# A change to a kernel

A Trainium2 kernel in Tile. Each change is traced through the code before it is run; then its result is given, and at the end why.

## The inputs

From the reference program:

~~~python
D_MODEL = 2048
BATCH = 1
SEQ = 512
DEPTH = 2
DEC_BATCH = 8
DEC_SEQ = 16
PAST_LEN = 256
CHUNK = 64
N_A = DEPTH // 2
N_B = DEPTH - N_A
EXPAND_A = 2
E_A = EXPAND_A * D_MODEL
POOL_WINDOWS = (2, 4, 8, 16)
N_POOL_GROUPS = len(POOL_WINDOWS)
G_A = E_A // N_POOL_GROUPS
POOL_PAD = max(POOL_WINDOWS) - 1
N_HEADS = 16
HEAD_DIM = D_MODEL // N_HEADS
W_B = N_HEADS * HEAD_DIM
Q_BLOCK = 128
EPS = 1e-6
F_BIAS_MEAN = 3.0
kernel_name = 'yoco_pool_fox_streaming_step'
_drawn_inputs = setup_inputs
def setup_inputs(seed: int = 0) -> dict:
    key = jax.random.key(seed)
    ks = jax.random.split(key, 20)
    f32 = jnp.float32
    nrm = lambda k, s: jax.random.normal(k, s, f32)
    return {
        'x_prompt': nrm(ks[0], (BATCH, SEQ, D_MODEL)),
        'x_sample': nrm(ks[1], (DEC_BATCH, DEC_SEQ, D_MODEL)),
        'cache_k': nrm(ks[2], (DEC_BATCH, PAST_LEN, N_HEADS, HEAD_DIM)),
        'cache_v': nrm(ks[3], (DEC_BATCH, PAST_LEN, N_HEADS, HEAD_DIM)),
        'cache_logf': jax.nn.log_sigmoid(F_BIAS_MEAN + nrm(ks[4], (DEC_BATCH, PAST_LEN, N_HEADS))),
        'state_pool': nrm(ks[5], (N_A, DEC_BATCH, POOL_PAD, E_A)),
        'norm_a': 1.0 + 0.02 * nrm(ks[6], (N_A, D_MODEL)),
        'w_in_a': nrm(ks[7], (N_A, D_MODEL, 2 * E_A)) * D_MODEL ** -0.5,
        'w_grp_a': nrm(ks[8], (N_A, N_POOL_GROUPS, G_A, G_A)) * G_A ** -0.5,
        'scale_a': 1.0 + 0.02 * nrm(ks[9], (N_A, E_A)),
        'w_out_a': nrm(ks[10], (N_A, E_A, D_MODEL)) * E_A ** -0.5,
        'norm_kv': 1.0 + 0.02 * nrm(ks[11], (D_MODEL,)),
        'w_kv': nrm(ks[12], (D_MODEL, 2 * W_B + N_HEADS)) * D_MODEL ** -0.5,
        'b_f': F_BIAS_MEAN + 0.1 * nrm(ks[13], (N_HEADS,)),
        'norm_b': 1.0 + 0.02 * nrm(ks[14], (N_B, D_MODEL)),
        'w_in_b': nrm(ks[15], (N_B, D_MODEL, 2 * W_B)) * D_MODEL ** -0.5,
        'w_out_b': nrm(ks[16], (N_B, W_B, D_MODEL)) * W_B ** -0.5,
        'norm_f': 1.0 + 0.02 * nrm(ks[17], (D_MODEL,)),
    }
def setup_inputs(seed=0):
    import zlib
    import numpy as np
    out = dict(_drawn_inputs(seed))
    spreads = {}
    factors = {'cache_logf': 8.6,
     'norm_a': 2.772,
     'scale_a': 5.918,
     'norm_kv': 2.903,
     'norm_b': 8.0,
     'norm_f': 7.971}
    for name, (base, spread) in spreads.items():
        noise = np.random.default_rng([zlib.crc32(name.encode()), seed]).standard_normal(out[name].shape)
        drawn = base * np.exp(spread * noise) if base else spread * noise
        out[name] = __import__('jax').numpy.asarray(drawn.astype(out[name].dtype))
    for name, factor in factors.items():
        out[name] = (out[name] * factor).astype(out[name].dtype)
    return out
~~~

## The kernel

This version passes the check below. Parts that the changes do not touch are left out, as marked.

~~~python
import numpy as np
from contextlib import ExitStack
import concourse.bass as bass
import concourse.tile as tile
from concourse import mybir
from concourse._compat import with_exitstack
from concourse.masks import make_identity
F32 = mybir.dt.float32
F32R = mybir.dt.float32r
AF = mybir.ActivationFunctionType
ALU = mybir.AluOpType
AX = mybir.AxisListType
PSUM = bass.MemoryType.PSUM
DRAM = bass.MemoryType.DRAM
P = 128
D = 2048
KT = D // P
NP = 512
NB = 8
NI = 16
NS = NB * NI
NT = NP + NS
TT = NT // P
HALF = NT // 2
E_A = 4096
G_A = 1024
PAST = 256
H = 16
PAD = 15
EPS = 1e-6
NEG = -1.0e30
SEG = PAD + NI
UW = PAD + NP + NB * SEG
@with_exitstack
def tile_yoco_step(ctx, tc, i, o):
    nc = tc.nc
    dma = nc.sync.dma_start
    store = nc.sync.dma_start
    const = ctx.enter_context(tc.tile_pool(name="const", bufs=1))
    big = ctx.enter_context(tc.tile_pool(name="big", bufs=1))
    wp = ctx.enter_context(tc.tile_pool(name="wp", bufs=1))
    dram = ctx.enter_context(tc.tile_pool(name="dram", bufs=1, space=DRAM))
    def csel(t, view, pattern, op, fill, base, cm):
        nc.gpsimd.affine_select(out=view, in_=view, pattern=pattern, compare_op=op, fill=fill, base=base,
                                channel_multiplier=cm)
    def newton_rsqrt(pool, v, r, shape, tag):
        a = pool.tile(shape, F32, tag=tag, name=tag)
        nc.scalar.activation(a, v, AF.Sqrt)
        nc.vector.reciprocal(r, a)
        nc.vector.tensor_tensor(a, r, r, op=ALU.mult)
        nc.vector.tensor_tensor(a, a, v, op=ALU.mult)
        nc.vector.tensor_scalar(a, a, -0.5, 1.5, op0=ALU.mult, op1=ALU.add)
# ... lines 53 to 60 stand in the diff
    cols = const.tile([P, 80], F32, name="cols")
    na_c, sc_c, nkv_c, nb_c = cols[:, 0:16], cols[:, 16:48], cols[:, 48:64], cols[:, 64:80]
    R = const.tile([P, NT], F32, name="R")
    ps = ctx.enter_context(tc.tile_pool(name="ps", bufs=1, space=PSUM))
    def split(hi, lo, x):
        nc.scalar.activation(hi, x, AF.Copy)
        nc.vector.tensor_tensor(lo, x, hi.bitcast(F32), op=ALU.subtract)
    def wchunk(src, nk, nn, scale=None):
        raw = wp.tile([P, nk, nn], F32, tag="raw", name="raw", bufs=4)
        dma(raw, src)
        if scale is not None:
            nc.vector.tensor_tensor(raw, raw, scale.unsqueeze(2).to_broadcast([P, nk, nn]), op=ALU.mult)
        hi = wp.tile([P, nk, nn], F32R, tag="whi", name="whi", bufs=3)
        lo = wp.tile([P, nk, nn], F32R, tag="wlo", name="wlo", bufs=3)
        split(hi, lo, raw)
        return hi, lo
    def mm3(acc_, wh, wl, xh, xl, first, last):
# ... lines 78 to 89 stand in the diff
    woutb = i["w_out_b"][0].rearrange("(kt p) n -> p kt n", p=P)
    wout = i["w_out_a"][0].rearrange("(kt p) n -> p kt n", p=P)
# ... lines 92 to 97 stand in the diff
            count[0] += 1
            if count[0] % 3 == 0:
                return psa.tile([P, 2, 512], F32, tag="mmx", name="mmx")
            return ps.tile([P, 2, 512], F32, tag="mm", name="mm", bufs=2)
        def load_rows(names, c0):
            rows = pa.tile([96, P], F32, tag="s0", name="rows")
            r0 = 0
            for nm in names:
                v = i[nm] if len(i[nm].shape) == 1 else i[nm][0]
                n = v.shape[0] // P
                dma(rows[r0 : r0 + n, :], v.rearrange("(r c) -> r c", c=P))
                r0 += n
            pc = tbank()
            transpose(pc[:, :r0], rows[:r0, :], r0)
            nc.vector.tensor_copy(cols[:, c0 : c0 + r0], pc[:, :r0])
        xq = [pa.tile([P, 4, TT, 256], F32, tag=t, name="xq") for t in ("dh", "dl")]
        ssq = pa.tile([P, TT, 2], F32, tag="mh", name="ssq", bufs=2)
        def load_eighth(e):
            x = xq[e // 4][:, e % 4]
            cs = slice(e * 256, (e + 1) * 256)
            dma(x[:, 4, :], i["x_sample"].rearrange("b s d -> (b s) d")[:, cs])
# ... lines 119 to 148 stand in the diff
            rs = pa.tile([P, TT], F32, tag="s1", name="rs")
            newton_rsqrt(pa, v, rs, [P, TT], "nr")
            for t in range(TT):
                dg = pa.tile([P, P], F32, tag="us", name="dg")
                nc.vector.tensor_scalar_mul(dg, ident, rs[:, t : t + 1])
# ... lines 154 to 164 stand in the diff
                        kk = 2 * c + k
# ... lines 166 to 195 stand in the diff
                    e0 = 2 * sh - 1
                    nc.vector.tensor_tensor(nx[:, e0:], cur[:, e0:], cur[:, e0 - sh : UW - sh], op=ALU.add)
                    cur, sh = nx, sh * 2
                dd = pa.tile([P, NT], F32, tag="tmp", name="dd")
                nc.vector.tensor_tensor(dd[:, : w - 1], cur[:, PAD : PAD + w - 1], inv[:, : w - 1], op=ALU.mult)
                nc.vector.tensor_tensor(dd[:, : w - 1], dd[:, : w - 1], ub[:, PAD : PAD + w - 1], op=ALU.subtract)
                nc.vector.scalar_tensor_tensor(dd[:, w - 1 : NP], cur[:, PAD + w - 1 : PAD + NP], 1.0 / w,
                                               ub[:, PAD + w - 1 : PAD + NP], op0=ALU.mult, op1=ALU.subtract)
                cseg = cur[:, PAD + NP :].rearrange("p (b s) -> p b s", s=SEG)
# ... lines 205 to 223 stand in the diff
            sg = pa.tile([P, 2, NT], F32, tag="sg", name="sg")
            for b in range(2):
                nc.vector.tensor_tensor(halves(sg[:, b, :]), pp[b][:, :, :HALF], halves(R), op=ALU.mult)
                nc.scalar.activation(sg[:, b, :], sg[:, b, :], AF.Silu)
            return sg
        def y_pair(g, p, sg):
            wg = i["w_grp_a"][0, g].rearrange("(kt p) n -> p kt n", p=P)
            pp = gemm_pair(wg[:, :, p * 2 * P : (p + 1) * 2 * P], 8, lambda k: (d8[0][:, k, :], d8[1][:, k, :]))
            mh = pa.tile([P, 2, NT], F32R, tag="mh", name="mh", bufs=2)
            ml = pa.tile([P, 2, NT], F32R, tag="ml", name="ml", bufs=2)
            for b in range(2):
                t = sg[:, b, :]
                e = g * 8 + p * 2 + b
                nc.vector.scalar_tensor_tensor(halves(t), pp[b][:, :, :HALF], sc_c[:, e : e + 1], halves(t), op0=ALU.mult,
                                               op1=ALU.mult)
                split(mh[:, b, :], ml[:, b, :], t)
            return mh, ml
        def out_pairs(g, p, m, after=None):
            k0 = g * 8 + p * 2
            for c in range(8):
                pp = gemm_pair(wout[:, k0 : k0 + 4, c * 2 * P : (c + 1) * 2 * P], 4,
                               lambda k: (m[k // 2][0][:, k % 2, :], m[k // 2][1][:, k % 2, :]))
                for b in range(2):
                    a = halves(acc[:, 2 * c + b, :])
                    nc.vector.tensor_tensor(a, pp[b][:, :, :HALF], a, op=ALU.add)
# ... lines 249 to 266 stand in the diff
            m = []
            for p in range(4):
                sg = gate_pair(g, p)
                if p == 2:
                    out_pairs(g, 0, m)
                    m = []
                m.append(y_pair(g, p, sg))
            pend = (g, 2, m)
        xh = big.tile([P, KT, NT], F32R, tag="xh", name="xh2")
        xl = big.tile([P, KT, NT], F32R, tag="xl", name="xl2")
        sq = pa.tile([P, NT], F32, tag="s0", name="sq")
        def after(k):
            split(xh[:, k, :], xl[:, k, :], acc[:, k, :])
            s = pa.tile([P, NT], F32, tag="tmp", name="sqk")
            if k == 0:
                nc.scalar.activation(sq, acc[:, k, :], AF.Square)
            else:
                nc.scalar.activation(s, acc[:, k, :], AF.Square)
# ... lines 285 to 296 stand in the diff
        psb = ctx2.enter_context(tc.tile_pool(name="psb", bufs=1, space=PSUM))
        Fq = pb.tile([P, 4, H], F32, name="Fq")
        FqS = pb.tile([P, 2, H], F32, name="FqS")
# ... lines 300 to 325 stand in the diff
                transpose(a[:, j * P : (j + 1) * P], t[:, j * P : (j + 1) * P])
            nc.scalar.activation(n[:, :4, :].rearrange("p t d -> p (t d)"), a, AF.Copy)
            yield
            b = tbank()
            transpose(b[:, :P], t[:, NP:NT])
# ... lines 331 to 338 stand in the diff
            kl = pb.tile([P, NP], F32R, tag="kl", name="kl")
            split(kh, kl, kt[:, :NP])
            return kt, kh, kl
        def v_block(h, kt):
            kn = pb.tile([P, TT, P], F32, tag="kn", name="kn")
            pp = proj(wkv, D + h * P, nkv_c, natural(kt, kn, o["k_prompt"], o["k_sample"], h))
            vt = pb.tile([P, NT], F32, tag="vt", name="vt")
            nc.vector.tensor_tensor(halves(vt), pp[:, :, :HALF], halves(R), op=ALU.mult)
            return vt
        def v_rows(h, vt, v):
            vn = pb.tile([P, TT, P], F32, tag="vn", name="vn")
            yield from natural(vt, vn, o["v_prompt"], o["v_sample"], h)
            vh = pb.tile([P, 3, P], F32R, tag="vh", name="vh")
            vl = pb.tile([P, 3, P], F32R, tag="vl", name="vl")
            split(vh, vl, vn[:, :3, :])
            v.extend((vn, vh, vl))
        def stream_rows(pi):
            for t in range(TT):
                for q in range(4):
                    a = tbank()
                    for j in range(4):
                        transpose(a[:, j * P : (j + 1) * P], acc[:, 4 * q + j, t * P : (t + 1) * P])
                    xr = pi.tile([P, 512], F32, tag="xr", name="xr", bufs=3)
                    nc.scalar.activation(xr, a, AF.Copy)
# ... lines 363 to 368 stand in the diff
            btri = pi.tile([P, NB, NI], F32, name="btri")
            nc.gpsimd.memset(btri, 1.0)
            csel(btri, btri, [[16, NB], [1, NI]], ALU.is_ge, 0.0, 0, -1)
            csel(btri, btri, [[-16, NB], [0, NI]], ALU.is_ge, 0.0, 0, 1)
            bm = pi.tile([P, NB], F32, name="bm")
            nc.gpsimd.memset(bm, 1.0)
            csel(bm, bm, [[-16, NB]], ALU.is_ge, 0.0, 0, 1)
            csel(bm, bm, [[16, NB]], ALU.is_ge, 0.0, 15, -1)
            sel2 = pi.tile([P, 2, 4, 32], F32, name="sel2")
            nc.gpsimd.memset(sel2, 0.0)
            csel(sel2, sel2[:, :, :, :NI], [[-64, 2], [-16, 4], [-1, NI]], ALU.not_equal, 1.0, 0, 1)
            cl = pi.tile([P, 2, NB, H], F32, name="cl")
            for kb in range(2):
                dma(cl[:, kb], i["cache_logf"][:, kb * P : (kb + 1) * P, :].rearrange("b p h -> p b h"))
            cl0, cl1 = (cl[:, kb].rearrange("p b h -> p (b h)") for kb in range(2))
            pcf = tbank()
            nc.tensor.matmul(pcf[:, :P], tri, cl0, start=True, stop=True)
            nc.tensor.matmul(pcf[:, P : 2 * P], ones, cl0, start=True, stop=False)
            nc.tensor.matmul(pcf[:, P : 2 * P], tri, cl1, start=False, stop=True)
            nc.tensor.matmul(pcf[:, 2 * P : 3 * P], ones, cl0, start=True, stop=False)
            nc.tensor.matmul(pcf[:, 2 * P : 3 * P], ones, cl1, start=False, stop=True)
            fc = pi.tile([P, 2, P], F32, name="fc")
            nc.vector.tensor_copy(fc, pcf[:, : 2 * P].rearrange("p (k n) -> p k n", n=P))
            tot = pi.tile([P, NB, H], F32, name="tot")
            nc.vector.tensor_tensor(tot, pcf[:, 2 * P : 3 * P].rearrange("p (b h) -> p b h", h=H),
                                    bm.unsqueeze(2).to_broadcast([P, NB, H]), op=ALU.mult)
            tots = pi.tile([P, H], F32, name="tots")
            nc.vector.tensor_reduce(tots, tot.rearrange("p b h -> p h b"), axis=AX.X, op=ALU.add)
            yield
            pft = tbank()
            for kb in range(2):
                transpose(pft[:, kb * P : (kb + 1) * P], fc[:, kb, :])
            fcs = pi.tile([P, PAST], F32, name="fcs")
            nc.vector.tensor_copy(fcs, pft[:, :PAST])
            dma(scC, fcs)
            yield
            pl = ps.tile([P, 2, 512], F32, tag="mm", name="pl", bufs=2)
            for k in range(KT):
                q = k % 4
                for n in range(2):
                    nc.tensor.matmul(pl[32 * q : 32 * q + 32, n, :HALF], wr[:, k, :], acc[:, k, n * HALF : (n + 1) * HALF],
                                     start=(k < 4), stop=(k >= 12))
            lt = pi.tile([P, NT], F32, name="lt")
            nc.vector.tensor_tensor(halves(lt), pl[:, :, :HALF], halves(R), op=ALU.mult)
            sel = pi.tile([P, H], F32, name="sel")
# ... lines 414 to 416 left out
            yield
            pz = tbank()
            for t in range(TT):
                nc.tensor.matmul(pz[:, t * H : (t + 1) * H], lt[:, t * P : (t + 1) * P], sel, start=True, stop=True)
            bf = pi.tile([P, H], F32, name="bf")
            dma(bf, i["b_f"].partition_broadcast(P))
            NZ = TT * H
            z = pi.tile([P, NZ], F32, name="z")
            nc.vector.tensor_tensor(z.rearrange("p (t h) -> p t h", h=H), pz[:, :NZ].rearrange("p (t h) -> p t h", h=H),
                                    bf.unsqueeze(1).to_broadcast([P, TT, H]), op=ALU.add)
# ... lines 427 to 471 left out
            pq = tbank()
# ... lines 473 to 480 left out
        pk = ctx2.enter_context(tc.tile_pool(name="pk", bufs=1))
# ... lines 482 to 493 left out
        def q_block(h, also=None):
            qt = pk.tile([P, NP], F32, tag="qt", name="qt")
            qs = qss[h % 2]
            pp = proj(winb, h * P, nb_c, also)
            sc = float(P) ** -0.5
            nc.vector.scalar_tensor_tensor(qt[:, :HALF], pp[:, 0, :HALF], sc, R[:, :HALF], op0=ALU.mult, op1=ALU.mult)
            nc.vector.scalar_tensor_tensor(qt[:, HALF:], pp[:, 1, : NP - HALF], sc, R[:, HALF:NP], op0=ALU.mult,
                                           op1=ALU.mult)
            nc.vector.scalar_tensor_tensor(qs[:, :, :NI], pp[:, 1, NP - HALF : HALF].rearrange("p (b s) -> p b s", s=NI), sc,
                                           R[:, NP:].rearrange("p (b s) -> p b s", s=NI), op0=ALU.mult, op1=ALU.mult)
            qh = pk.tile([P, NP], F32R, tag="qh", name="qh")
            ql = pk.tile([P, NP], F32R, tag="ql", name="ql")
            split(qh, ql, qt)
            return qt, qh, ql, qs.rearrange("p b s -> p (b s)")
        def gate_block(h, also=None):
            sg = pb.tile([P, NT], F32, tag="vt", name="sgb")
            pp = proj(winb, D + h * P, nb_c, also)
            nc.vector.tensor_tensor(halves(sg), pp[:, :, :HALF], halves(R), op=ALU.mult)
            nc.scalar.activation(sg, sg, AF.Silu)
            if h == H - 1:
                while work:
                    tick()
            nc.vector.tensor_tensor(og[:, h, :], og[:, h, :], sg, op=ALU.mult)
        def load_sums(h):
            fk = pk.tile([P, NP], F32, tag="fk", name="fk")
            dma(fk, scP[h].partition_broadcast(P))
            fs = pk.tile([P, 2, PAST + NS], F32, tag="fs", name="fs")
            for q in range(4):
                dma(fs[32 * q : 32 * q + 32, :, :PAST],
                    scC.rearrange("(g q h) k -> q h g k", g=2, q=4)[q, h].partition_broadcast(32))
            for g in range(2):
                dma(fs[:, g, PAST:], scN[h].partition_broadcast(P))
            return fk, fs
        def load_keys(h):
            kc = pk.tile([P, 2 * NB, P], F32, tag="kc", name="kc")
            dma(kc, i["cache_k"][:, :, h, :].rearrange("b (k p) d -> p (b k) d", p=P))
            return kc
        def load_values(h):
            vc = pk.tile([P, 2 * NB, P], F32, tag="vc", name="vc")
            dma(vc, i["cache_v"][:, :, h, :].rearrange("b (k p) d -> p (b k) d", p=P))
            return vc
        def attn(h, kt, kh, kl, v, q_, fk, fs, kc, vc):
# ... lines 536 to 553 left out
            def new(t):
# ... lines 555 to 569 left out
                rw = pk.tile([P, 1], F32, tag="rw", name="rw", bufs=2)
                nc.scalar.activation(s, s, AF.Exp, bias=mx, accum_out=rw)
                nc.vector.reciprocal(rw, rw)
                nc.vector.tensor_scalar_mul(s, s, rw)
            def turn_new(t):
                kw = (t + 1) * P
                ts = slice(t * P, kw)
                a = tbank()
                for j in range(t + 1):
                    transpose(a[:, j * P : (j + 1) * P], pr[t][:, j * P : (j + 1) * P])
                n = min(t + 1, 3)
                av = a[:, : n * P].rearrange("p (j q) -> p j q", q=P)
                nc.scalar.activation(pth[:, :n, ts], av, AF.Copy)
                nc.vector.tensor_tensor(ptl[:, :n, ts], av, pth[:, :n, ts].bitcast(F32), op=ALU.subtract)
                if t == 3:
                    nc.scalar.activation(pt3, a[:, 3 * P :], AF.Copy)
            kct = pk.tile([P, NB * P], F32, tag="kct", name="kct")
            turn_keys(kct, 0, 0)
            if h:
                yield
            turn_keys(kct, 0, 1)
            yield
            while not q_:
                yield
            qt, qh, ql, qsf = q_
            s2 = pk2.tile([P, 2, PAST + NS], F32, tag="s2", name="s2")
            pr = [pk2.tile([P, (t + 1) * P], F32, tag=f"p{t}", name="pr") for t in range(4)]
            running(kct, 0)
            new(0)
            yield
            kct = pk.tile([P, NB * P], F32, tag="kct", name="kct")
            turn_keys(kct, 1, 0)
            yield
            turn_keys(kct, 1, 1)
            yield
            new(1)
            yield
            running(kct, 1)
            nc.vector.tensor_tensor(s2[:, :, PAST:], s2[:, :, PAST:], smf, op=ALU.add)
            mx = pk.tile([P, 2], F32, tag="mx2", name="mx2", bufs=2)
            nc.vector.tensor_reduce(mx, s2, axis=AX.X, op=ALU.max, negate=True)
            rw = pk.tile([P, 2], F32, tag="rw2", name="rw2", bufs=2)
            for g in range(2):
                nc.scalar.activation(s2[:, g, :], s2[:, g, :], AF.Exp, bias=mx[:, g : g + 1], accum_out=rw[:, g : g + 1])
# ... lines 614 to 616 left out
            yield
            new(2)
            yield
            new(3)
            yield
            pth = pk2.tile([P, 3, NP], F32R, tag="pth", name="pth")
            ptl = pk2.tile([P, 3, NP], F32R, tag="ptl", name="ptl")
            turn_new(0)
            turn_new(1)
# ... lines 626 to 639 stand in the diff
            po = psb.tile([P, 512], F32, tag="s", name="po", bufs=2)
            for g in range(2):
                for q in range(4):
                    for kb in range(2):
                        nc.tensor.matmul(po[32 * q : 32 * q + 32, g * P : (g + 1) * P], pts[:, g, kb, 32 * q : 32 * q + 32],
                                         vc[:, 2 * (4 * g + q) + kb, :], start=(kb == 0), stop=False)
                nc.tensor.matmul(po[:, g * P : (g + 1) * P], pts[:, g, 2, :], vn[:, 4, :], start=False, stop=True)
                if g == 0:
                    yield
            ob = pk2.tile([P, 2, P], F32, tag="ob", name="ob")
            nc.vector.tensor_copy(ob, po[:, : 2 * P].rearrange("p (g d) -> p g d", g=2))
            yield
            op = psb.tile([P, 512], F32, tag="s", name="op", bufs=2)
            for j in range(3):
                js = slice(j * P, NP)
                nc.tensor.matmul(op[:, js], vh[:, j, :], pth[:, j, js], start=(j == 0), stop=False)
                nc.tensor.matmul(op[:, js], vh[:, j, :], ptl[:, j, js], start=False, stop=False)
                nc.tensor.matmul(op[:, js], vl[:, j, :], pth[:, j, js], start=False, stop=False)
            nc.tensor.matmul(op[:, 3 * P :], vn[:, 3, :], pt3, start=False, stop=True)
            nc.scalar.activation(og[:, h, :NP], op, AF.Copy)
            a = tbank()
            for g in range(2):
                transpose(a[:, g * P : (g + 1) * P], ob[:, g, :])
# ... lines 663 to 717 stand in the diff
        split(oh[:, h, :], ol[:, h, :], og[:, h, :])
    yn = big.tile([P, TT, D], F32, tag="acc", name="yn")
    with tc.tile_pool(name="pc", bufs=1) as pc, tc.tile_pool(name="psc", bufs=1, space=PSUM) as psc:
        nf = pc.tile([P, D], F32, name="nf")
        dma(nf, i["norm_f"].partition_broadcast(P))
        ssq = pc.tile([P, TT, 4], F32, name="ssq")
        def mmx(out, t, wh, wl, k, first, last):
            ts = slice(t * P, (t + 1) * P)
            nc.tensor.matmul(out, oh[:, k, ts], wh, start=first, stop=False)
            nc.tensor.matmul(out, ol[:, k, ts], wh, start=False, stop=False)
            nc.tensor.matmul(out, oh[:, k, ts], wl, start=False, stop=last)
        def rows_done(out, t, n):
            y = yn[:, t, n * 512 : (n + 1) * 512]
            nc.vector.tensor_tensor(y, out, y, op=ALU.add)
            junk = pc.tile([P, 512], F32, tag="junk", name="junk", bufs=2)
            nc.scalar.activation(junk, y, AF.Square, accum_out=ssq[:, t, n : n + 1])
            nc.vector.tensor_tensor(y, y, nf[:, n * 512 : (n + 1) * 512], op=ALU.mult)
        def finish_rows(t):
            v = pc.tile([P, 1], F32, tag="v", name="v", bufs=2)
            nc.vector.tensor_reduce(v, ssq[:, t, :], axis=AX.X, op=ALU.add)
            nc.vector.tensor_scalar(v, v, 1.0 / D, EPS, op0=ALU.mult, op1=ALU.add)
            r = pc.tile([P, 1], F32, tag="r", name="r", bufs=2)
            newton_rsqrt(pc, v, r, [P, 1], "n2")
            dst = o["y_prompt"][0][t * P : (t + 1) * P, :] if t < 4 else o["y_sample"].rearrange("b s d -> (b s) d")
            for q in range(2):
                c = slice(q * 1024, (q + 1) * 1024)
                if q:
                    nc.scalar.activation(yn[:, t, c], yn[:, t, c], AF.Copy, scale=r)
                else:
                    nc.vector.tensor_scalar_mul(yn[:, t, c], yn[:, t, c], r)
                store(dst[:, c], yn[:, t, c])
        for n in range(4):
            cs = slice(n * 512, (n + 1) * 512)
            dma(yn[:, :, cs], xres[:, :, cs])
            u = [ps.tile([P, 2, 512], F32, tag="mm", name="mmf", bufs=2) for _ in range(2)]
            f = psc.tile([P, 512], F32, tag="f", name="f", bufs=2)
            outs = [u[0][:, 0, :], u[0][:, 1, :], u[1][:, 0, :], u[1][:, 1, :], f]
            if n < 3:
                ws = []
                for k in range(H):
                    wh, wl = wchunk(woutb[:, k, cs].unsqueeze(1), 1, 512)
                    if k < H - 2:
                        for t in range(TT):
                            mmx(outs[t], t, wh[:, 0], wl[:, 0], k, k == 0, False)
                    else:
                        ws.append((wh, wl, k))
                for t in range(TT):
                    for wh, wl, k in ws:
                        mmx(outs[t], t, wh[:, 0], wl[:, 0], k, False, k == H - 1)
                    rows_done(outs[t], t, n)
            else:
                fh = pc.tile([P, H, 512], F32R, name="fh")
                fl = pc.tile([P, H, 512], F32R, name="fl")
                for k in range(H):
                    raw = wp.tile([P, 1, 512], F32, tag="raw", name="raw", bufs=4)
                    dma(raw, woutb[:, k, cs].unsqueeze(1))
# ... lines 774 to 800 left out
~~~

## The check

Each version is built for the chip and then run in the instruction-level simulator with its race detector on. The run must end, and the outputs must be finite and agree with the reference within bounds. A version can fail by a data race, a semaphore race, a deadlock, NaN or inf, wrong values, a read of memory that it has not written, or a refusal by the build. The simulator fills memory that was never written with NaN and refuses most reads of bytes that still belong to an earlier tile. Tile gives a tile its slot at its first write; tiles of one tag take their slots in the order in which the code first writes them, while other ready work may be reordered; a deadlock over slots is found when the kernel is built.

## Change 1, to the kernel above

~~~diff
--- before.py
+++ after.py
@@ -53,8 +53,6 @@
         nc.vector.tensor_tensor(r, r, a, op=ALU.mult)
     ident = const.tile([P, P], F32, name="ident")
     make_identity(nc, ident)
-    ones = const.tile([P, P], F32, name="ones")
-    nc.vector.memset(ones, 1.0)
     inv = const.tile([P, 16], F32, name="inv")
     for t in range(16):
         nc.vector.memset(inv[:, t : t + 1], 1.0 / (t + 1))
@@ -78,12 +76,36 @@
         for w, x, f, l in ((wh, xh, first, False), (wh, xl, False, False), (wl, xh, False, last)):
             for s in range(2):
                 nc.tensor.matmul(acc_[:, s, :HALF], w, x[:, s * HALF : (s + 1) * HALF], start=f, stop=l)
+    work = []
+    def tick():
+        while work:
+            try:
+                next(work[0])
+                return
+            except StopIteration:
+                work.pop(0)
+    def make_ones(pool, tag):
+        t = pool.tile([P, P], F32, tag=tag, name="ones")
+        nc.vector.memset(t, 1.0)
+        return t
     def halves(t):
         return t.rearrange("p (s n) -> p s n", s=2)
     def tbank():
         return ps.tile([P, 512], F32, tag="t", name="tb", bufs=2)
     def transpose(out, x, n=P):
         nc.tensor.transpose(out, x, ident[:n, :n])
+    def proj(src, c0, scale, also=None):
+        pp = ps.tile([P, 2, 512], F32, tag="mm", name="mmb", bufs=2)
+        for c in range(4):
+            wh, wl = wchunk(src[:, 4 * c : 4 * c + 4, c0 : c0 + P], 4, P, scale[:, 4 * c : 4 * c + 4])
+            for k in range(4):
+                kk = 4 * c + k
+                mm3(pp, wh[:, k, :], wl[:, k, :], xh[:, kk, :], xl[:, kk, :], kk == 0, kk == KT - 1)
+                if kk % 2:
+                    if also is not None and kk > 1:
+                        next(also, None)
+                    tick()
+        return pp
     win = i["w_in_a"][0].rearrange("(kt p) n -> p kt n", p=P)
     wkv = i["w_kv"].rearrange("(kt p) n -> p kt n", p=P)
     winb = i["w_in_b"][0].rearrange("(kt p) n -> p kt n", p=P)
@@ -92,6 +114,8 @@
     xh = big.tile([P, KT, NT], F32R, tag="xh", name="xh")
     xl = big.tile([P, KT, NT], F32R, tag="xl", name="xl")
     acc = big.tile([P, KT, NT], F32, tag="acc", name="acc")
+    ordered = ctx.enter_context(ExitStack())
+    ordered.enter_context(tc.manual_schedule(engines={mybir.EngineType.PE}))
     with tc.tile_pool(name="pa", bufs=1) as pa, tc.tile_pool(name="psa", bufs=1, space=PSUM) as psa:
         count = [0]
         def psmm():
@@ -119,30 +143,38 @@
             dma(x[:, :4, :], i["x_prompt"][0].rearrange("(t p) d -> p t d", p=P)[:, :, cs])
             if e == 0:
                 load_rows(("norm_a",), 0)
-            if e == 7:
-                load_rows(("scale_a", "norm_kv", "norm_b"), 16)
+        def turn_eighth(e):
+            x = xq[e // 4][:, e % 4]
             ks = slice(2 * e, 2 * e + 2)
             tp = ps.tile([P, 2, P], F32, tag="t", name="tp", bufs=2)
             for j in range(2):
                 transpose(tp[:, j, :], x[:, 4, j * P : (j + 1) * P])
-            nc.vector.tensor_copy(acc[:, ks, NP:], tp)
             xg = pa.tile([P, 2, P], F32, tag="tmp", name="xg")
             nc.vector.tensor_tensor(xg, tp, na_c[:, ks].unsqueeze(2).to_broadcast([P, 2, P]), op=ALU.mult)
             split(xh[:, ks, NP:], xl[:, ks, NP:], xg)
+            nc.scalar.activation(acc[:, ks, NP:], tp, AF.Copy)
+            yield
             for j in range(2):
                 k = 2 * e + j
-                tp = tbank()
+                if j:
+                    tp = psa.tile([P, 512], F32, tag="mmx", name="tpx")
+                else:
+                    tp = tbank()
                 for t in range(4):
                     transpose(tp[:, t * P : (t + 1) * P], x[:, t, j * P : (j + 1) * P])
                 nc.scalar.activation(xh[:, k, :NP], tp, AF.Copy, scale=na_c[:, k : k + 1])
                 nc.vector.scalar_tensor_tensor(xl[:, k, :NP], tp, na_c[:, k : k + 1], xh[:, k, :NP].bitcast(F32),
                                                op0=ALU.mult, op1=ALU.subtract)
-                nc.vector.tensor_copy(acc[:, k, :NP], tp)
-        def squares(q):
-            for t in range(TT):
-                junk = pa.tile([P, 4, 256], F32, tag="sg", name="junk")
-                nc.scalar.activation(junk, xq[q][:, :, t, :], AF.Square, accum_out=ssq[:, t, q : q + 1])
+                if j:
+                    nc.vector.tensor_copy(acc[:, k, :NP], tp)
+                else:
+                    nc.scalar.activation(acc[:, k, :NP], tp, AF.Copy)
+                yield
+        def squares(q, t):
+            junk = pa.tile([P, 4, 256], F32, tag="sg", name="junk")
+            nc.scalar.activation(junk, xq[q][:, :, t, :], AF.Square, accum_out=ssq[:, t, q : q + 1])
         def norm_rows():
+            ones = make_ones(pa, "s0")
             v = pa.tile([P, TT], F32, tag="st", name="v")
             nc.vector.tensor_reduce(v, ssq, axis=AX.X, op=ALU.add)
             nc.vector.tensor_scalar(v, v, 1.0 / D, EPS, op0=ALU.mult, op1=ALU.add)
@@ -154,11 +186,11 @@
                 pr = tbank()
                 nc.tensor.matmul(pr[:, :P], ones, dg, start=True, stop=True)
                 nc.vector.tensor_copy(R[:, t * P : (t + 1) * P], pr[:, :P])
-        def gemm_pair(src, nkt, xs, hook=None):
+        def gemm_pair(src, nkt, xs, before=None, hook=None):
             pp = [psmm(), psmm()]
             for c in range(nkt // 2):
-                if hook is not None:
-                    hook(c)
+                if before is not None:
+                    before(c)
                 wh, wl = wchunk(src[:, 2 * c : 2 * c + 2, :], 2, 2 * P)
                 for b in range(2):
                     for k in range(2):
@@ -166,30 +198,41 @@
                         xhi, xlo = xs(kk)
                         mm3(pp[b], wh[:, k, b * P : (b + 1) * P], wl[:, k, b * P : (b + 1) * P], xhi, xlo, kk == 0,
                             kk == nkt - 1)
+                        if hook is not None:
+                            hook(c, 2 * b + k)
+                    if hook is None:
+                        tick()
             return pp
         def xs(k):
             return xh[:, k, :], xl[:, k, :]
-        def u_pair(g, p, last, hook=None):
+        def u_pair(g, p, last, before=None, hook=None):
             c0 = g * G_A + p * 2 * P
             w = 2 << g
-            pp = gemm_pair(win[:, :, c0 : c0 + 2 * P], KT, xs, hook)
             st = pa.tile([NB * PAD, 2 * P], F32, tag="st", name="st")
             dma(st, i["state_pool"][0].rearrange("b s e -> (b s) e")[:, c0 : c0 + 2 * P])
-            po = pa.tile([NB * PAD, 2 * P], F32, tag="st", name="po")
+            prev = [None]
+            def states(c):
+                if before is not None:
+                    before(c)
+                if c == 7:
+                    prev[0] = tbank()
+                    for b in range(2):
+                        transpose(prev[0][:, b * P : b * P + NB * PAD], st[:, b * P : (b + 1) * P], NB * PAD)
+            pp = gemm_pair(win[:, :, c0 : c0 + 2 * P], KT, xs, states, hook)
+            us = pa.tile([P, 2, NB * PAD], F32, tag="us", name="us")
             for b in range(2):
                 ub = pa.tile([P, UW], F32, tag="ub", name="ub")
                 seg = ub[:, PAD + NP :].rearrange("p (b s) -> p b s", s=SEG)
                 nc.gpsimd.memset(ub[:, :PAD], 0.0)
-                tp = tbank()
-                transpose(tp[:, : NB * PAD], st[:, b * P : (b + 1) * P], NB * PAD)
-                nc.scalar.activation(seg[:, :, :PAD], tp[:, : NB * PAD].rearrange("p (b s) -> p b s", s=PAD), AF.Copy)
+                nc.scalar.activation(seg[:, :, :PAD], prev[0][:, b * P : b * P + NB * PAD].rearrange("p (b s) -> p b s", s=PAD),
+                                     AF.Copy)
                 nc.vector.tensor_tensor(ub[:, PAD : PAD + HALF], pp[b][:, 0, :HALF], R[:, :HALF], op=ALU.mult)
                 nc.vector.tensor_tensor(ub[:, PAD + HALF : PAD + NP], pp[b][:, 1, : NP - HALF], R[:, HALF:NP],
                                         op=ALU.mult)
                 nc.vector.tensor_tensor(seg[:, :, PAD:], pp[b][:, 1, NP - HALF : HALF].rearrange("p (b s) -> p b s", s=NI),
                                         R[:, NP:].rearrange("p (b s) -> p b s", s=NI), op=ALU.mult)
-                us = pa.tile([P, NB * PAD], F32, tag="us", name="us")
-                nc.vector.tensor_copy(us.rearrange("p (b s) -> p b s", s=PAD), seg[:, :, NI:])
+                nc.scalar.activation(us[:, b, :].rearrange("p (b s) -> p b s", s=PAD), seg[:, :, NI:], AF.Copy)
+                nc.scalar.activation(last[:, 2 * p + b, :], ub[:, NP : NP + PAD], AF.Copy)
                 cur, sh = ub, 1
                 for lv in range(g + 1):
                     nx = pa.tile([P, UW], F32, tag=f"s{lv % 2}", name="sw")
@@ -205,19 +248,28 @@
                 nc.vector.scalar_tensor_tensor(dd[:, NP:].rearrange("p (b s) -> p b s", s=NI), cseg[:, :, PAD:], 1.0 / w,
                                                seg[:, :, PAD:], op0=ALU.mult, op1=ALU.subtract)
                 split(d8[0][:, 2 * p + b, :], d8[1][:, 2 * p + b, :], dd)
+            work.append(pool_rows(g, p, us, last))
+        def pool_rows(g, p, us, last):
+            c0 = g * G_A + p * 2 * P
+            po = pa.tile([NB * PAD, 2 * P], F32, tag="st", name="po")
+            yield
+            yield
+            for b in range(2):
+                for _ in range(3):
+                    yield
                 tq = tbank()
-                transpose(tq[: NB * PAD, :P], us)
+                transpose(tq[: NB * PAD, :P], us[:, b, :])
                 nc.scalar.activation(po[:, b * P : (b + 1) * P], tq[: NB * PAD, :P], AF.Copy)
-                nc.scalar.activation(last[:, 2 * p + b, :], ub[:, NP : NP + PAD], AF.Copy)
-                if p == 3 and b == 1:
-                    tq = tbank()
-                    transpose(tq[: 8 * PAD, :P], last.rearrange("p n s -> p (n s)"))
-                    pq = pa.tile([8 * PAD, P], F32, tag="us", name="pq")
-                    nc.scalar.activation(pq, tq[: 8 * PAD, :P], AF.Copy)
-                    for n in range(8):
-                        e0 = g * G_A + n * P
-                        store(o["pool_prompt"][0, 0][:, e0 : e0 + P], pq[n * PAD : (n + 1) * PAD, :])
             store(o["pool_sample"][0].rearrange("b s e -> (b s) e")[:, c0 : c0 + 2 * P], po)
+            if p == 3:
+                yield
+                tq = tbank()
+                transpose(tq[: 8 * PAD, :P], last.rearrange("p n s -> p (n s)"))
+                pq = pa.tile([8 * PAD, P], F32, tag="st", name="pq")
+                nc.scalar.activation(pq, tq[: 8 * PAD, :P], AF.Copy)
+                for n in range(8):
+                    e0 = g * G_A + n * P
+                    store(o["pool_prompt"][0, 0][:, e0 : e0 + P], pq[n * PAD : (n + 1) * PAD, :])
         def gate_pair(g, p):
             c0 = E_A + g * G_A + p * 2 * P
             pp = gemm_pair(win[:, :, c0 : c0 + 2 * P], KT, xs)
@@ -249,18 +301,33 @@
                     if after is not None:
                         after(2 * c + b)
         d8 = []
+        turns = []
         def start(c):
-            load_eighth(c)
-            if c % 4 == 3:
-                squares(c // 4)
+            if c == 0:
+                load_eighth(0)
+                for _ in turn_eighth(0):
+                    pass
+            if c < 7:
+                load_eighth(c + 1)
+                turns.append(turn_eighth(c + 1))
+            else:
+                load_rows(("scale_a", "norm_kv", "norm_b"), 16)
+            for t in ((), (), (), (0,), (1,), (2,), (3,), (4,))[c]:
+                squares(0, t)
             if c == 7:
+                for t in range(TT):
+                    squares(1, t)
+        def start_turn(c, u):
+            if u < 3 and c < 7:
+                next(turns[-1], None)
+            if c == 7 and u == 3:
                 norm_rows()
                 d8.extend(pa.tile([P, 8, NT], F32R, tag=t, name=t) for t in ("dh", "dl"))
         pend = None
         for g in range(4):
             last = pa.tile([P, 8, PAD], F32, tag="pp", name="last")
             for p in range(4):
-                u_pair(g, p, last, start if g + p == 0 else None)
+                u_pair(g, p, last, *((start, start_turn) if g + p == 0 else ()))
                 if pend is not None:
                     out_pairs(*pend)
                     pend = None
@@ -285,12 +352,18 @@
                 nc.vector.tensor_tensor(sq, sq, s, op=ALU.add)
         out_pairs(*pend, after)
         R = const.tile([P, NT], F32, tag="R", name="R2")
-        v = pa.tile([P, NT], F32, tag="ub", name="v2")
-        for s in range(2):
-            pr = tbank()
-            nc.tensor.matmul(pr[:, :HALF], ones, sq[:, s * HALF : (s + 1) * HALF], start=True, stop=True)
-            nc.vector.tensor_scalar(v[:, s * HALF : (s + 1) * HALF], pr[:, :HALF], 1.0 / D, EPS, op0=ALU.mult, op1=ALU.add)
-        newton_rsqrt(pa, v, R, [P, NT], "s1")
+        def norm_stream():
+            ones = make_ones(pa, "us")
+            v = pa.tile([P, NT], F32, tag="ub", name="v2")
+            yield
+            for s in range(2):
+                pr = tbank()
+                nc.tensor.matmul(pr[:, :HALF], ones, sq[:, s * HALF : (s + 1) * HALF], start=True, stop=True)
+                nc.vector.tensor_scalar(v[:, s * HALF : (s + 1) * HALF], pr[:, :HALF], 1.0 / D, EPS, op0=ALU.mult,
+                                        op1=ALU.add)
+            newton_rsqrt(pa, v, R, [P, NT], "s1")
+        work.append(norm_stream())
+        pk0 = proj(wkv, 0, nkv_c)
     xres = dram.tile([P, TT, D], F32, name="xres")
     with ExitStack() as ctx2:
         pb = ctx2.enter_context(tc.tile_pool(name="pb", bufs=1))
@@ -300,26 +373,6 @@
         scP = dram.tile([H, NP], F32, name="scP")
         scC = dram.tile([P, PAST], F32, name="scC")
         scN = dram.tile([H, NS], F32, name="scN")
-        work = []
-        def tick():
-            while work:
-                try:
-                    next(work[0])
-                    return
-                except StopIteration:
-                    work.pop(0)
-        def proj(src, c0, scale, also=None):
-            pp = ps.tile([P, 2, 512], F32, tag="mm", name="mmb", bufs=2)
-            for c in range(4):
-                wh, wl = wchunk(src[:, 4 * c : 4 * c + 4, c0 : c0 + P], 4, P, scale[:, 4 * c : 4 * c + 4])
-                for k in range(4):
-                    kk = 4 * c + k
-                    mm3(pp, wh[:, k, :], wl[:, k, :], xh[:, kk, :], xl[:, kk, :], kk == 0, kk == KT - 1)
-                    if kk % 2:
-                        if also is not None and kk > 1:
-                            next(also, None)
-                        tick()
-            return pp
         def natural(t, n, p_out, s_out, h):
             a = tbank()
             for j in range(4):
@@ -331,8 +384,9 @@
             nc.scalar.activation(n[:, 4, :], b[:, :P], AF.Copy)
             store(p_out[0, :, h, :].rearrange("(t p) d -> p t d", p=P), n[:, :4, :])
             store(s_out[:, :, h, :].rearrange("b s d -> (b s) d"), n[:, 4, :])
-        def k_block(h):
-            pp = proj(wkv, h * P, nkv_c)
+        def k_block(h, pp=None):
+            if pp is None:
+                pp = proj(wkv, h * P, nkv_c)
             kt = pb.tile([P, NT], F32, tag="kt", name="kt", bufs=2)
             nc.vector.tensor_tensor(halves(kt), pp[:, :, :HALF], halves(R), op=ALU.mult)
             kh = pb.tile([P, NP], F32R, tag="kh", name="kh")
@@ -363,6 +417,7 @@
                     dma(xres[:, t, q * 512 : (q + 1) * 512], xr)
                     yield
         def forget(pi, wr):
+            ones = make_ones(pi, "ones")
             tri = pi.tile([P, P], F32, name="tri")
             nc.gpsimd.memset(tri, 1.0)
             csel(tri, tri, [[1, P]], ALU.is_ge, 0.0, 0, -1)
@@ -626,14 +681,14 @@
             pt3 = pk2.tile([P, P], F32, tag="p0", name="pt3")
             yield
             pts = pk2.tile([P, 2, 3, P], F32, tag="pts", name="pts")
+            turn_new(2)
+            yield
             for g in range(2):
                 a = tbank()
                 for j in range(3):
                     transpose(a[:, j * P : (j + 1) * P], s2[:, g, j * P : (j + 1) * P])
                 nc.scalar.activation(pts[:, g].rearrange("p j n -> p (j n)"), a[:, : 3 * P], AF.Copy)
                 yield
-            turn_new(2)
-            yield
             turn_new(3)
             yield
             vn, vh, vl = v
@@ -663,55 +718,55 @@
             nc.scalar.activation(og[:, h, NP:].rearrange("p (b s) -> p b s", s=NI),
                                  a[:, : 2 * P].rearrange("p (b s) -> p b s", s=32)[:, :, :NI], AF.Copy)
             yield
-        with tc.manual_schedule(engines={mybir.EngineType.PE}):
-            with tc.tile_pool(name="pi", bufs=1) as pi:
-                wr = pi.tile([P, KT, 32], F32, name="wr")
-                nc.gpsimd.memset(wr, 0.0)
-                dma(wr[:, :, :H], wkv[:, :, 2 * D : 2 * D + H])
-                nc.vector.tensor_tensor(wr[:, :, :H], wr[:, :, :H], nkv_c.unsqueeze(2).to_broadcast([P, KT, H]), op=ALU.mult)
-                rows = stream_rows(pi)
-                fg = forget(pi, wr)
-                ks_ = k_block(0)
-                work.append(rows)
-                vt = v_block(0, ks_[0])
-                work.clear()
-                next(fg)
-                next(rows)
-                next(rows)
-                next(fg)
-                next(fg)
+        with tc.tile_pool(name="pi", bufs=1) as pi:
+            wr = pi.tile([P, KT, 32], F32, name="wr")
+            nc.gpsimd.memset(wr, 0.0)
+            dma(wr[:, :, :H], wkv[:, :, 2 * D : 2 * D + H])
+            nc.vector.tensor_tensor(wr[:, :, :H], wr[:, :, :H], nkv_c.unsqueeze(2).to_broadcast([P, KT, H]), op=ALU.mult)
+            rows = stream_rows(pi)
+            fg = forget(pi, wr)
+            ks_ = k_block(0, pk0)
+            work.append(rows)
+            vt = v_block(0, ks_[0])
+            work.clear()
+            next(fg)
+            next(rows)
+            next(rows)
+            next(fg)
+            next(fg)
+            v, q_ = [], []
+            kc, vc = load_keys(0), load_values(0)
+            def both(*gens):
+                for a in gens[0]:
+                    for g in gens[1:]:
+                        next(g, None)
+                    yield
+                for g in gens[1:]:
+                    for a in g:
+                        yield
+            work.append(both(fg, rows))
+            q_.extend(q_block(0, v_rows(0, vt, v)))
+            while work:
+                tick()
+            sums = load_sums(0)
+        pk2 = ctx2.enter_context(tc.tile_pool(name="pk2", bufs=1))
+        og = big.tile([P, H, NT], F32, tag="acc", name="og")
+        for h in range(H):
+            if h:
+                kc, sums = load_keys(h), load_sums(h)
+                ks_ = k_block(h)
+                vt = v_block(h, ks_[0])
                 v, q_ = [], []
-                kc, vc = load_keys(0), load_values(0)
-                def both(*gens):
-                    for a in gens[0]:
-                        for g in gens[1:]:
-                            next(g, None)
-                        yield
-                    for g in gens[1:]:
-                        for a in g:
-                            yield
-                work.append(both(fg, rows))
-                q_.extend(q_block(0, v_rows(0, vt, v)))
-                while work:
-                    tick()
-                sums = load_sums(0)
-            pk2 = ctx2.enter_context(tc.tile_pool(name="pk2", bufs=1))
-            og = big.tile([P, H, NT], F32, tag="acc", name="og")
-            for h in range(H):
-                if h:
-                    kc, sums = load_keys(h), load_sums(h)
-                    ks_ = k_block(h)
-                    vt = v_block(h, ks_[0])
-                    v, q_ = [], []
-                    rows_ = v_rows(h, vt, v)
-                    if h < H - 1:
-                        gate_block(h - 1, rows_)
-                    vc = load_values(h)
-                work.append(attn(h, *ks_, v, q_, *sums, kc, vc))
-                if h:
-                    q_.extend(q_block(h, None if h < H - 1 else rows_))
-            gate_block(H - 2)
-            gate_block(H - 1)
+                rows_ = v_rows(h, vt, v)
+                if h < H - 1:
+                    gate_block(h - 1, rows_)
+                vc = load_values(h)
+            work.append(attn(h, *ks_, v, q_, *sums, kc, vc))
+            if h:
+                q_.extend(q_block(h, None if h < H - 1 else rows_))
+        gate_block(H - 2)
+        gate_block(H - 1)
+    ordered.close()
     oh = big.tile([P, H, NT], F32R, tag="xh", name="oh")
     ol = big.tile([P, H, NT], F32R, tag="xl", name="ol")
     for h in range(H):
~~~

### Trace

1. The diff, in order.
- Const `ones` is removed. `make_ones(pool, tag)` appears, as do an outer `work`/`tick` and an outer `proj`.
- `manual_schedule(engines={PE})` now opens before `pa` and closes at `ordered.close()`, so phase A's PE stream is fixed too.
- `turn_eighth` becomes a generator (tags tmp, t, mmx). `squares(q, t)` is now per row tile. `norm_rows` makes ones in tag s0.
- `gemm_pair` gains `before`, `hook` and a `tick()` after each b.
- `u_pair` loads `st` before the GEMM and transposes both halves into one `prev` bank at c == 7. `us` becomes [P, 2, 120].
- `pool_rows` (tags st, t) is queued on `work`. It turns `us` into `po`, and for p == 3 it makes `pq`, now in tag st.
- `start`/`start_turn` drive the eighths. `norm_stream` and `pk0 = proj(...)` run inside `pa`.
- `k_block` accepts `pp`, `forget` makes its own ones, `turn_new(2)` moves before the `pts` loop, and the tail is re-indented.

2. Names and space. The `ones` readers are `norm_rows`, `norm_stream` and `forget`, and each now binds it locally before its first matmul. Const gives back 512 B per partition and `us` grows by 480 B. PSUM in phase A is mm 2 slots x 2 banks, t 2 x 1 and mmx 1 x 2, which is 8 banks, exactly the 16 KiB per partition. `tpx` is one bank inside the two-bank mmx slot, so nothing grows.

3. First u_pair, (g, p) = (0, 0). The two `psmm()` calls set count to 1 and 2, so both accumulators are mm and mmx is free for `tpx`. At c = 0 eighth 0 is loaded and turned whole, and eighth 1 is loaded. Hooks u = 0, 1, 2 run the three stages of `turns[-1]`: the sample columns, then k = 2e, then k = 2e+1. Chunk c+1 reads xh for kk = 2(c+1) and 2(c+1)+1, which are exactly eighth c+1's k values, and hook u = 2 of chunk c has already written them. At c = 6 eighth 7 is loaded and turned, and c = 7 reads it. This closes in code order.

4. xq and squares. Is half 0 still present for `squares(0, t)` at c = 3 to 7? `xq[0]` is tag dh, and d8 takes dh and dl only after `norm_rows` at c = 7, u = 3. By then `squares(1, t)` has been emitted in `start(7)`. All five rows of both q are written to ssq before the reduce. Sound.

5. Tag st in (0, 0). It has one slot, since `pa` has bufs=1 and no override is given. The `st` DMA is first. Its two readers are the c == 7 transposes in `states`, emitted before hook u = 3, where `v` takes tag st. `prev` holds one t bank while the five `pr` banks in `norm_rows` pass through the other. Each `pr` is freed by its own vector copy into R, so this moves on.

6. Work queued after (0, 0): `work.append(pool_rows(0, 0, us, last))`. `pend` is None, so the loop goes directly to `u_pair(0, 1)`. There hook is None, so `gemm_pair` ticks twice per chunk, 16 in all, of which 14 come before `states(7)`.

7. Running `pool_rows(0, 0)` over those ticks. Ticks 1 and 2 reach the two bare yields, and ticks 3, 4, 5 the three yields of b = 0. Tick 6 emits `tq = tbank()`, the transpose of us[:, 0] and the ACT copy into `po[:, :P]`, then yields. Ticks 7 and 8 yield. Tick 9 emits the second `tq`, its transpose, the copy into `po[:, P:]` and the store. Tick 9 falls in c = 4 (chunk 4 has ticks 9 and 10), well before c = 7.

8. Who owns tag st during this? In `u_pair(0, 1)` the line `dma(st, i["state_pool"]...)` comes before `gemm_pair`, hence before tick 6. The order of first writes in tag st is st(0,0), v, st(0,1), po(0,0). So po(0,0) can have the slot only after st(0,1) is released. st(0,1)'s readers are `transpose(prev[0][:, ...], st[:, ...])`, emitted at c == 7.

9. Is that only a delay? Tag t has `bufs=2`. At ticks 6 and 9 the PE writes tq0 and tq1, whose source us(0,0) is ready. The only reader of tq0 is the ACT copy into po(0,0), and tq1's likewise. Both copies lack a destination slot until st(0,1) is released. prev(0,0) was freed by its ACT copies in the previous u_pair, so tq0 and tq1 hold exactly the two t banks.

10. At c == 7, `prev[0] = tbank()` asks for a third t tile. Its first write is the transpose of st(0,1). The chain is:
- prev(0,1) waits for tq0 or tq1 to be released;
- their release waits for the copies into po(0,0);
- po(0,0) waits for the st slot;
- the st slot waits for the transposes of st(0,1), which are the writes of prev(0,1).

This is a closed cycle.

11. Could reordering open it? The PE stream is held in written order by `manual_schedule`, with both tq transposes before prev. Even with a free PE, tiles of tag t are first written in code order, so tq0 and tq1 come before prev. ACT is free to reorder but has no slot for po. Could po take the slot before st(0,1)? The st(0,1) DMA stands first in the code, and first writes within a tag keep that order. mmx is no help, since `prev` comes from `tbank()`.

12. Contrast with the old code. There po was also written (b = 0) while st still had a reader (b = 1). Only tq0 was stuck, tp0's bank had been freed, and tp1 could use it, after which st was released. One stuck bank of two is harmless, whereas the new text sticks both.

13. Remaining places, briefly. `norm_stream` runs in the ticks of `pk0`'s proj. Its `R` is the new R2, and `k_block(0, pk0)` reads it afterwards. The mm tag has two slots, and pk0 holds one across the pool change. `turn_new(2)` before the `pts` loop has pr[2] from new(2), written earlier. `oh`/`ol` come after `ordered.close()`. None of these shows a fault that would come earlier.

14. Weighing. The cycle in u_pair(0, 1) exists on every schedule that keeps per-tag order, and needs neither timing nor data. A cycle over slots is found at build time, ahead of any simulated value or race. The forecast is a deadlock over tags st and t in the second u_pair.

Verdict before the run: it deadlocks (chance of passing: 5 in 100).

### Result

The version deadlocked.

~~~text
DeadlockException: Deadlock detected!
Tile ub_943 (needed by I-944, InstMemset from kernel.py::226) is waiting for a slot of tag 'ub' (without tag= or offset=, a tile's tag is its name) of pool 'pa' (bufs=1); all of that tag's slots are held by ub_926.
Tile po_692 (needed by I-767, InstActivation from kernel.py::262) is waiting for a slot of tag 'st' of pool 'pa' (bufs=1); all of that tag's slots are held by st_670.
Tile tb_892 (needed by I-893, InstMatmult from kernel.py::96) is waiting for a slot of tag 't' of pool 'ps' (bufs=2); all of that tag's slots are held by tb_765, tb_816.
Tile whi_1027 (needed by I-1029, InstActivation from kernel.py::64) is waiting for a slot of tag 'whi' (without tag= or offset=, a tile's tag is its name) of pool 'wp' (bufs=3); all of that tag's slots are held by whi_897, whi_966, whi_997.
Tile raw_1152 (needed by I-1153, InstDMACopy from kernel.py::68) is waiting for a slot of tag 'raw' (without tag= or offset=, a tile's tag is its name) of pool 'wp' (bufs=4); all of that tag's slots are held by raw_1025, raw_1058, raw_1088, raw_1122.
If the tiles on a line above must be live at the same time, raise bufs= for their tag or give some of them another tag.
  line 852, in kernel: with tile.TileContext(nc) as tc:
~~~

## Trying a fix

Step 10 found it: tb_892 is `prev`, waiting behind tb_765 and tb_816, the two `tq` banks; their copies need po_692, which waits for st_670. The ub, whi and raw lines are followers. The state load has to follow `pool_rows`, without costing another slot.

~~~diff
--- before.py
+++ after.py
@@ -209,10 +209,13 @@
             c0 = g * G_A + p * 2 * P
             w = 2 << g
-            st = pa.tile([NB * PAD, 2 * P], F32, tag="st", name="st")
-            dma(st, i["state_pool"][0].rearrange("b s e -> (b s) e")[:, c0 : c0 + 2 * P])
+            st = None
             prev = [None]
             def states(c):
+                nonlocal st
                 if before is not None:
                     before(c)
+                if c == 5:
+                    st = pa.tile([NB * PAD, 2 * P], F32, tag="st", name="st")
+                    dma(st, i["state_pool"][0].rearrange("b s e -> (b s) e")[:, c0 : c0 + 2 * P])
                 if c == 7:
                     prev[0] = tbank()
~~~

Ten ticks precede `states(5)`, so both `tq` copies, `po` and its store come before the new `st` in tag order; `pq` of p == 3 drains at tick 10 of `gate_pair(g, 0)`. In the first pair `st` still precedes `v`. No slot or byte is added. The remaining risk is a second fault, such as the SBUF total or something in the left-out lines, hidden by a deadlock this early. Chance of passing: 85 in 100.

The patched version passed the check.

The run confirms that the build completes and the outputs agree; nothing was run on a chip. The patch cures the fault and adds no slot; in the code the load now stands after chunks 0 to 4. "has to follow `pool_rows`" is too strong even with no new slot: transposing `st` into `prev` before tick 6 would also break this cycle, because `st` is then released before `po` needs the slot and the two `tq` tiles can pass through the other t bank. That variant was not run. A tag of its own for `po` would break the cycle too, but takes the extra slot that the try ruled out. "Ten ticks precede `states(5)`" fails for the first pair, whose hook replaces the ticks, but no `pool_rows` is queued there.

## Why change 1 failed

The rule comes from how Tile gives out slots: tiles of one tag take slots in written order, and a slot stays held until its readers are done. Where the tag has one slot, the later tile's first write must therefore not be what frees the only bank that the earlier tile's last reader could get. Before the change only one `tq` could be stuck behind `po`, and the second `tp` still had the other t bank.

On a chip. The build stops while the instructions are being ordered, so no program exists and nothing reaches a chip.

The trace in hindsight. The forecast was right, and steps 8 to 10 decided it. Step 2's 480 B is the growth of the tile `us` alone; the slot of tag "us", which the 512 B `dg` already shared, grows by 448 B. Step 1 says that `gemm_pair` gains `hook` and a `tick()` after each b: it already had a `hook`, whose call before each chunk is now `before`, while the new `hook` runs after each k, and the tick is made only where `hook` is None. The recount agrees: 2 ticks in each of 8 chunks give 16, 14 of them before c == 7, and the copies fall on ticks 6 and 9. Step 12 rightly names what protected the old code. The patched version changes only where the state load stands, so its pass shows that, for the simulator's check, the places examined in steps 3, 4, 5 and 13 hid no second fault: the turned eighths, the squares, `norm_rows`, `norm_stream` and the moved `turn_new(2)`.

To carry over. When a load is moved ahead of a loop and deferred work with a tile of the same one-slot tag is run inside that loop, list the first writes of the tag in code order and count how many PSUM banks the deferred work holds before the load's last reader needs one.
